# A change to a kernel

A Trainium2 kernel in Tile for eight cores. Each change is traced through the code before it is run; then its result is given, and at the end why.

## The inputs

From the reference program:

~~~python
D_MODEL = 2048
BATCH = 1
SEQ = 512
DEPTH = 1
NSA_WIDTH = D_MODEL // 2
GLA_WIDTH = D_MODEL - NSA_WIDTH
MIX_WIDTH = NSA_WIDTH + GLA_WIDTH
NSA_HEAD_DIM = 64
NSA_HEADS = NSA_WIDTH // NSA_HEAD_DIM
NSA_KV_HEADS = 4
NSA_Q_PER_KV = NSA_HEADS // NSA_KV_HEADS
CMP_BLOCK = 32
CMP_STRIDE = 16
SEL_BLOCK = 64
N_SEL = 16
WINDOW = 512
N_BRANCH = 3
GLA_HEADS = 4
GLA_DV = GLA_WIDTH // GLA_HEADS
GLA_DK = GLA_DV // 2
GLA_GATE_RANK = 16
GLA_GATE_NORM = 16.0
GLA_CHUNK = 64
N_GROUPS = 4
EXPERTS_PER_GROUP = 8
N_EXPERTS = N_GROUPS * EXPERTS_PER_GROUP
TOP_K = 2
EXPERT_FF = D_MODEL // 4
MOE_BLOCK = 128
EPS = 1e-6
NEG = -1e30
FORCE = 1e30
IN_SPLITS = (NSA_HEADS * NSA_HEAD_DIM,
             2 * N_BRANCH * NSA_KV_HEADS * NSA_HEAD_DIM,
             N_BRANCH * NSA_HEADS,
             GLA_HEADS * GLA_DK,
             GLA_HEADS * GLA_DK,
             GLA_HEADS * GLA_DV,
             GLA_HEADS * GLA_DV,
             GLA_GATE_RANK)
~~~

The reference program's inputs, by name, type and shape, before any split over the cores:

~~~text
x: bfloat16 [1, 512, 2048]
c: bfloat16 [1, 2048]
w_ada: bfloat16 [1, 2048, 12288]
b_ada: bfloat16 [1, 12288]
norm1_w: bfloat16 [1, 2048]
w_in: bfloat16 [1, 2048, 5696]
cmp_pos_k: bfloat16 [1, 32, 64]
cmp_w1_k: bfloat16 [1, 2048, 64]
cmp_w2_k: bfloat16 [1, 64, 64]
cmp_pos_v: bfloat16 [1, 32, 64]
cmp_w1_v: bfloat16 [1, 2048, 64]
cmp_w2_v: bfloat16 [1, 64, 64]
gla_w_gate2: bfloat16 [1, 16, 512]
gla_b_gate: bfloat16 [1, 512]
gla_norm_w: bfloat16 [1, 256]
w_out: bfloat16 [1, 2048, 2048]
norm2_w: bfloat16 [1, 2048]
w_router_group: bfloat16 [1, 2048, 4]
b_router_group: bfloat16 [1, 4]
w_router_expert: bfloat16 [1, 2048, 32]
b_router_expert: bfloat16 [1, 32]
w_expert_gate: bfloat16 [1, 32, 2048, 512]
w_expert_up: bfloat16 [1, 32, 2048, 512]
w_expert_down: bfloat16 [1, 32, 512, 2048]
norm_f_w: bfloat16 [2048]
~~~

## The kernel

This version passes the check below. Parts that the changes do not touch are left out, as marked.

~~~python
import numpy as np
import ml_dtypes
from contextlib import ExitStack
from concourse import mybir, bass
AX = ("core_a", "core_b", "hbm")
BF = mybir.dt.bfloat16
F16 = mybir.dt.float16
F32 = mybir.dt.float32
I32 = mybir.dt.int32
AF = mybir.ActivationFunctionType
OP = mybir.AluOpType
X = mybir.AxisListType.X
DUMP = None
def input_shard_spec():
    return {
        "x": (None, AX, None),
        "w_expert_gate": (None, AX, None, None),
        "w_expert_up": (None, AX, None, None),
        "w_expert_down": (None, AX, None, None),
    }
def _consts():
    p = np.arange(128)
    ident = np.eye(128)
    cmask = np.where(p[None, :] > p[:, None], -1e30, 0.0)
    t = p[:, None] + 128 * np.arange(4)[None, :]
    n = np.arange(32)
    ok = (16 * n[None, None, :] + 31 <= t[:, :, None]) & (n[None, None, :] < 31)
    cm = np.where(ok, 0.0, -1e30).reshape(128, 128)
    cb = np.concatenate([ident, np.ones((128, 128)), cmask, cm], 1).astype(ml_dtypes.bfloat16)
    tri = ((p[:, None] % 64) < (p[None, :] % 64)).astype(np.float32)
    tid = 64 * np.arange(8)[None, :] + (p[:, None] % 64)
    ch = np.concatenate([ident, np.broadcast_to(np.arange(512), (128, 512)), tri, np.ones((128, 128)), tid], 1).astype(np.float16)
# ... lines 33 to 48 left out
    kpos = np.broadcast_to(np.tile(np.arange(512), 2), (2, 1024)).astype(np.float16)
    ccen = np.broadcast_to(16 * n + 15.5, (2, 32)).astype(np.float16)
    psel = np.zeros((8, 8, 128), np.float32)
    for c in range(8):
        for r in range(8):
            if r // 2 == c // 2:
                psel[c, r, :] = 1.0
    return cb, ch, cf, slope, kpos, ccen, psel
def kernel(tc, ins, outs):
    nc = tc.nc
    V, S, T, G = nc.vector, nc.scalar, nc.tensor, nc.gpsimd
# ... lines 60 to 69 left out
    def dump(name, ap):
        if DUMP is not None:
            DUMP(nc, name, ap)
    loads = []
    def load(o, i, depth=3, eng=None):
        d = (eng or nc.sync).dma_start(out=o, in_=i)
        if depth and len(loads) >= depth:
            tc.add_manual_dep(d.ins, loads[-depth].ins.name,
                              mybir.DependencyInfo(mybir.DependencyClass.Sync, mybir.DependencyReason.DATA), reason="throttle")
        loads.append(d)
        return d
    def after_(d, prev):
        tc.add_manual_dep(d.ins, prev.ins.name,
                          mybir.DependencyInfo(mybir.DependencyClass.Sync, mybir.DependencyReason.DATA), reason="order")
    with ExitStack() as es:
        P = es.enter_context(tc.sbuf_pool(name="sb", bufs=1))
        PP = es.enter_context(tc.psum_pool(name="ps", bufs=1))
        cnt = [0]
        def sb(shape, dt, name, tag=None, bufs=1):
            cnt[0] += 1
            return P.tile(shape, dt, name=name, tag=tag or f"u_{name}", bufs=bufs)
        def ps(shape, dt=F32, tag="b", name=None):
            cnt[0] += 1
            return PP.tile(shape, dt, name=f"p{cnt[0]}", tag=tag, bufs=6 if tag == "b" else 2)
        ET = mybir.EngineType
        es.enter_context(tc.manual_schedule(engines={ET.PE, ET.SP}))
        pid = nc.sync.partition_id()
        pidv = nc.vector.partition_id()
        S.preload_act_table_set("natural_log_exp_and_others")
# ... lines 99 to 101 left out
        cb = sb([128, 512], BF, "cb")
        nc.sync.dma_start(out=cin[:], in_=ins["c"][0, :].rearrange("(p k) -> p k", k=16))
        nc.sync.dma_start(out=cb[:], in_=d_cb[:, :])
        nc.sync.dma_start(out=xs[:], in_=ins["x"][0])
        cf = sb([128, 128 + 64 + 4 + 4 + 128], F32, "cf")
        nc.sync.dma_start(out=vecs[0:96, :], in_=ins["b_ada"][0, :].rearrange("(v p) -> v p", p=128))
        nc.sync.dma_start(out=vecs[96:112, :], in_=ins["norm1_w"][0, :].rearrange("(v p) -> v p", p=128))
        nc.sync.dma_start(out=vecs[112:128, :], in_=ins["norm2_w"][0, :].rearrange("(v p) -> v p", p=128))
        nc.sync.dma_start(out=cf[:], in_=d_cf[:, :])
        wada = ins["w_ada"][0].rearrange("(p k) n -> p k n", k=16)
        wa = {}
        def load_ada(v, depth=3):
            if v in (2, 3):
                if 2 not in wa:
                    wz = sb([128, 2, 16, 256], BF, "wa23", tag="z16")
                    wa[2], wa[3] = wz[:, 0, :, :], wz[:, 1, :, :]
            else:
                wa[v] = sb([128, 16, 256], BF, f"wa{v}", tag="e1g", bufs=2)[:]
            for kk in range(2):
                load(wa[v][:, 8 * kk:8 * kk + 8, :], wada[:, 8 * kk:8 * kk + 8, ds(pid * 256 + v * 2048, 256)], depth=depth)
# ... lines 122 to 125 left out
        WA = sb([128, 16, 512], BF, "winA", tag="x0")
        WB = sb([128, 16, 536], BF, "winB", tag="x1")
# ... lines 128 to 147 left out
        KC = sb([66, 32], F16, "KC")
# ... lines 149 to 167 left out
        identb, onesb, maskb, cmaskb = cb[:, 0:128], cb[:, 128:256], cb[:, 256:384], cb[:, 384:512]
# ... lines 169 to 173 left out
        m2s = sb([128, 8], F32, "m2s")
        m2r = sb([128, 8, 8], F32, "m2r")
# ... lines 176 to 178 left out
        ssr = sb([8, 512], F32, "ssr")
        g8 = [list(range(8))]
        cc = es1 = tc.collective(replica_groups=g8, shared_outs=[m1r[:], m2r[:], ssr[:]] + [t[:] for t in hr], sems=7)
        ctx1 = ExitStack()
        cc = ctx1.enter_context(es1)
        sems = list(cc.sems)
        def ag(c_, dst, src, sem, pat="R p f -> S p R f"):
            return c_.remote_dma_broadcast_einops(dst, src, remote_sem=sem, repeat=pat)
        t16 = sb([128, 16], F32, "t16")
        sc16 = sb([128, 16], F16, "sc16")
        V.tensor_scalar(out=t16[:], in0=cin[:], scalar1=-60.0, scalar2=None, op0=OP.max)
        S.activation(out=t16[:], in_=t16[:], func=AF.Exp, scale=-1.0)
        V.tensor_scalar(out=t16[:], in0=t16[:], scalar1=1.0, scalar2=None, op0=OP.add)
        V.reciprocal(out=t16[:], in_=t16[:])
        V.tensor_tensor(out=sc16[:], in0=t16[:], in1=cin[:], op=OP.mult)
        def gemv(pm, col, v):
            for j in range(2):
                for k in range(16):
                    T.matmul(pm[:, col + j:col + j + 1], lhsT=wa[v][:, k, j * 128:(j + 1) * 128], rhs=sc16[:, k:k + 1],
                             start=(k == 0), stop=(k == 15))
# ... lines 199 to 204 left out
        S.activation(out=sq[:], in_=xT[:], func=AF.Square)
# ... lines 206 to 209 left out
        S.activation(out=rst[:], in_=pms[:, 0:64], func=AF.Ln, scale=1.0 / 2048, bias=epsc)
        S.activation(out=rst[:], in_=rst[:], func=AF.Exp, scale=-0.5)
        xnr = rst[:].unsqueeze(1).to_broadcast([128, 4, 64])
        ii = []
        def send_x(i):
            V.tensor_tensor(out=hs[i], in0=xT[:, 4 * i:4 * i + 4, :], in1=xnr, op=OP.mult)
            ii.append(ag(cc, hr[i][:].rearrange("p r k t -> p r (k t)"), hs[i].rearrange("p k t -> p (k t)"), sems[1 + i]))
# ... lines 217 to 226 left out
        i0 = ag(cc, m1r[:], m1s[:], sems[0])
        send_x(2)
        send_x(3)
        cc.wait_inc(sems[0], i0, acquire=[m1r[:]])
        mv = sb([128, 6, 16], F32, "mv")
        def fin_mod(dst_v, r, col):
            V.tensor_tensor(out=mv[:, dst_v, :].rearrange("p (r j) -> p r j", j=2), in0=r[:, :, col:col + 2],
                            in1=vt[:, dst_v * 16:(dst_v + 1) * 16].rearrange("p (r j) -> p r j", j=2), op=OP.add)
# ... lines 235 to 237 left out
        V.scalar_tensor_tensor(out=s1[:], in0=mv[:, 1, :], scalar=1.0, in1=vt[:, 96:112], op0=OP.add, op1=OP.mult)
        for i in range(4):
            cc.wait_inc(sems[1 + i], ii[i], acquire=[hr[i][:]])
            for k in range(4):
                dt = 4 * i + k
# ... lines 243 to 272 left out
        def load_w(kind, e, src, lst, tl, after=None, depth=3):
            lst[e] = [None] * 16
            kk = 16 // len(tl)
            for a_, (tg_, nb) in enumerate(tl):
                t_ = sb([128, kk, 512], BF, f"w{kind}{e}_{a_}", tag=tg_, bufs=nb)
                for q_ in range(kk // 4):
                    k0 = kk * a_ + 4 * q_
                    d_ = load(t_[:, 4 * q_:4 * q_ + 4, :], src[e].rearrange("(k p) f -> p k f", p=128)[:, k0:k0 + 4, :], depth=depth)
                    if after is not None:
                        after_(d_, after)
                for q_ in range(kk):
                    lst[e][kk * a_ + q_] = (t_, q_)
        def load_e(e, tags, depth=3):
            for (kind, src, lst) in (("g", wge, wgt), ("u", wue, wup)):
                load_w(kind, e, src, lst, tags[kind], depth=depth)
        load_e(0, {"g": [("e0g", 1)], "u": [("e0u", 1)]})
        tt_src = [(WA, 0), (WA, 128), (WA, 256), (WA, 384), (WB, 0), (WB, 128)]
        def projT(b, n=1):
            w, o = tt_src[b]
            pt = ps([128, 512])
            for k in range(16):
                T.matmul(pt[:], lhsT=w[:, k, o:o + 128], rhs=hr[k // 4][:, :, k % 4, :], start=(k == 0), stop=(k == 15))
                if n > 1 and k % (16 // n) == 16 // n - 1 and k < 15:
                    yield None
            yield pt
        q32 = sb([128, 512], F32, "q32", tag="g0")
        k32 = sb([128, 512], F32, "k32", tag="g1")
        sog = sb([128, 512], F16, "sog")
        kcx = sb([128, 16 + 512 + 16], F16, "kcvc", tag="kcvc")
        kcvc = kcx[:, 16:528]
        vn = sb([128, 4, 256], F16, "vn", tag="vn")
# ... lines 304 to 307 left out
        V.tensor_scalar(out=Qa[0:64, 0, :], in0=pq[0:64, :], scalar1=0.125, scalar2=None, op0=OP.mult)
        V.tensor_scalar(out=Qa[0:64, 1, :], in0=pq[64:128, :], scalar1=0.125, scalar2=None, op0=OP.mult)
        (pks,) = projT(1)
        S.activation(out=Ka[0:64, 0, :], in_=pks[0:64, :], func=AF.Copy)
        V.tensor_copy(Ka[0:64, 1, :], pks[64:128, :])
        (pgq,) = projT(2)
        S.activation(out=q32[:], in_=pgq[:], func=AF.Copy, scale=128.0 ** -0.5)
        for tt in range(4):
# ... lines 316 to 325 left out
        for tt in range(4):
            T.transpose(plr[:, tt * 128:(tt + 1) * 128], lrn[:, tt, :], identh)
        V.tensor_copy(lrT[:], plr[:])
        bg = sb([128, 2], F32, "bg")
# ... lines 330 to 333 left out
        V.tensor_scalar(out=gsg[:], in0=gate[:], scalar1=-60.0, scalar2=None, op0=OP.max)
        S.activation(out=gsg[:], in_=gsg[:], func=AF.Exp, scale=-1.0)
        V.tensor_scalar(out=gsg[:], in0=gsg[:], scalar1=1.0, scalar2=None, op0=OP.add)
        V.reciprocal(out=gate[:], in_=gsg[:])
        zb = sb([128, 512], F32, "zb", tag="g2")
        V.tensor_scalar(out=zb[:], in0=pz[:], scalar1=bg[:, 0:1], scalar2=None, op0=OP.add)
        na = sb([128, 512], F32, "na", tag="g3")
        V.scalar_tensor_tensor(out=na[:], in0=zb[:], scalar=-1.0, in1=zb[:], op0=OP.mult, op1=OP.min)
        S.activation(out=na[:], in_=na[:], func=AF.Exp)
        S.activation(out=na[:], in_=na[:], func=AF.Ln, bias=onec)
        V.scalar_tensor_tensor(out=zb[:], in0=zb[:], scalar=0.0, in1=na[:], op0=OP.min, op1=OP.subtract)
# ... lines 345 to 353 left out
        V.tensor_tensor(out=dcy[:], in0=g3[:, :, 63], in1=Gst[:], op=OP.subtract)
        S.activation(out=dcy[:], in_=dcy[:], func=AF.Exp, scale=1.0 / 16)
        ref = sb([128, 16], F32, "ref")
        V.tensor_copy(ref[:], g4[:, :, 16])
        D = sb([128, 16, 32], F32, "D", tag="g2")
        V.tensor_tensor(out=D[:], in0=g4, in1=ref[:].unsqueeze(2).to_broadcast([128, 16, 32]), op=OP.subtract)
        V.tensor_scalar(out=D[:], in0=D[:], scalar1=38.0 * 16, scalar2=-38.0 * 16, op0=OP.min, op1=OP.max)
        units = [(h, b, qt) for h in range(2) for b in range(2) for qt in range(4)]
        PT = {}
# ... lines 363 to 377 left out
        def trans(u_, pe):
            h, b, qt = u_
            if (h, b) not in PT:
                PT[(h, b)] = sb([128, 4, 512], F16, "PT", tag="PT", bufs=2)
            pt = ps([128, 4, 128], F16)
            for kt in range(qt + 1):
                T.transpose(pt[:, kt, :], pe[:, kt * 128:(kt + 1) * 128], identh)
            S.activation(out=PT[(h, b)][:, 0:qt + 1, qt * 128:(qt + 1) * 128], in_=pt[:, 0:qt + 1, :], func=AF.Copy)
        def pvmm(h, b):
            for kt in range(4):
                T.matmul(pP[64 * h:64 * h + 64, 128 * kt:512], lhsT=vn[:, kt, 64 * b:64 * b + 64], rhs=PT[(h, b)][:, kt, 128 * kt:512],
                         start=(b == 0 and kt == 0), stop=True, skip_group_check=True)
# ... lines 390 to 411 left out
        def filler():
            alt_ = 0
            for pgk in projT(3, 4):
                alt_ = 1 - alt_
                yield alt_
            S.activation(out=k32[:], in_=pgk[:], func=AF.Copy)
            E1 = sb([128, 512], F32, "E1", tag="g3")
            D2 = D[:].rearrange("p a b -> p (a b)")
            S.activation(out=E1[:], in_=D2, func=AF.Exp, scale=1.0 / 16)
            qt_ = sb([128, 512], F32, "qt_", tag="g5")
            V.tensor_tensor(out=qt_[:], in0=q32[:], in1=E1[:], op=OP.mult)
            E2 = sb([128, 512], F32, "E2", tag="g3")
            S.activation(out=E2[:], in_=D2, func=AF.Exp, scale=-1.0 / 16)
            KA = sb([128, 8, 2, 64], F32, "KA", tag="g6")
# ... lines 426 to 431 left out
            r2 = ref[:].rearrange("p (c s) -> p c s", s=2)
            g5 = Gc[:].rearrange("p (c s t) -> p c s t", s=2, t=32)
            V.tensor_tensor(out=D1[:], in0=r2[:, :, 1:2].to_broadcast([128, 8, 32]), in1=g5[:, :, 0, :], op=OP.subtract)
            S.activation(out=D1[:], in_=D1[:], func=AF.Exp, scale=1.0 / 16)
            V.tensor_tensor(out=KA[:, :, 1, 0:32], in0=k4[:, :, 0, :], in1=D1[:], op=OP.mult)
            Dq = sb([128, 8, 64], F32, "Dq", tag="g3")
            G.tensor_tensor(out=Dq[:], in0=g3, in1=Gst[:].unsqueeze(2).to_broadcast([128, 8, 64]), op=OP.subtract)
            S.activation(out=Dq[:], in_=Dq[:], func=AF.Exp, scale=1.0 / 16)
            qg = sb([128, 512], F16, "qg")
            V.scalar_tensor_tensor(out=qg[:], in0=q32[:], scalar=16.0, in1=Dq[:].rearrange("p a b -> p (a b)"), op0=OP.mult, op1=OP.mult)
            Dk = sb([128, 8, 64], F32, "Dk", tag="g2")
            G.tensor_tensor(out=Dk[:], in0=g3[:, :, 63:64].to_broadcast([128, 8, 64]), in1=g3, op=OP.subtract)
# ... lines 444 to 446 left out
            for pkcvc in projT(5, 4):
                alt_ = 1 - alt_
                yield alt_
            S.activation(out=kcvc, in_=pkcvc[:], func=AF.Copy)
            pA = ps([64, 8, 64])
            for c in range(8):
                for s_ in range(2):
                    T.matmul(pA[:, c, 32 * s_:32 * s_ + 32], lhsT=KA[:, c, s_, :], rhs=qt_[:, 64 * c + 32 * s_:64 * c + 32 * s_ + 32],
                             start=True, stop=True, skip_group_check=True)
            yield 1
            A16 = sb([128, 4, 128], F16, "A16", tag="A16")
            G.memset(A16[:], 0.0)
            pA4 = pA[:].rearrange("p (c two) t -> p c two t", two=2)
            czb = czf[0:64, :].unsqueeze(1).to_broadcast([64, 4, 64])
            V.tensor_tensor(out=A16[0:64, :, 0:64], in0=pA4[:, :, 0, :], in1=czb, op=OP.mult)
            V.tensor_tensor(out=A16[64:128, :, 64:128], in0=pA4[:, :, 1, :], in1=czb, op=OP.mult)
            pkd = ps([128, 4, 128], F16)
            for tt in range(4):
                T.transpose(pkd[:, tt, :], kd[:, tt * 128:(tt + 1) * 128], identh)
            kdn = sb([128, 4, 128], F16, "kdn", tag="k2")
            S.activation(out=kdn[:], in_=pkd[:], func=AF.Copy)
            ppT = ps([128, 32], BF)
# ... lines 469 to 474 left out
            for l in range(32):
                n0 = l // 16
                for (ph, lo) in ((phk, 0), (phv, 64)):
                    T.matmul(ph[:, n0:n0 + 32], lhsT=W1[lo:lo + 64, l, :], rhs=kv16[lo:lo + 64, 2 * n0:2 * n0 + 32, l % 16],
                             start=(l == 0), stop=(l == 31), skip_group_check=True)
                if l % 16 == 15 and l < 31:
                    yield 1
            yield 1
            hb = sb([64, 2, 2], F32, "hb")
            V.memset(hid[:], 0.0)
# ... lines 485 to 497 left out
            for pog in projT(4, 4):
                alt_ = 1 - alt_
                yield alt_
            th = sb([128, 512], F32, "th", tag="g3")
            V.tensor_scalar(out=th[:], in0=pog[:], scalar1=-60.0, scalar2=None, op0=OP.max)
            S.activation(out=th[:], in_=th[:], func=AF.Exp, scale=-1.0)
            S.activation(out=th[:], in_=th[:], func=AF.Ln, bias=onec)
            S.activation(out=th[:], in_=th[:], func=AF.Exp, scale=-1.0)
            V.tensor_tensor(out=sog[:], in0=th[:], in1=pog[:], op=OP.mult)
            pU = [ps([128, 4, 128]), ps([128, 4, 128])]
            for c in range(7):
                lo = 64 * (c % 2)
                T.matmul(pU[c % 2][:, c // 2, :], lhsT=kdn[lo:lo + 64, c // 2, :], rhs=vn[lo:lo + 64, c // 2, 128:256],
                         start=True, stop=True, skip_group_check=True)
            U0 = sb([128, 4, 128], F16, "U0", tag="k1")
            U1 = sb([128, 4, 128], F16, "U1", tag="kcvc")
            S.activation(out=U0[:], in_=pU[0][:], func=AF.Copy)
            V.tensor_copy(U1[:, 0:3, :], pU[1][:, 0:3, :])
            Us = [U0, U1]
            S32 = [sb([128, 128], F32, "S32", tag="S32", bufs=2) for _ in range(2)]
            S16 = sb([128, 8, 128], F16, "S16", tag="S16")
            prev = None
            for c in range(7):
                cur = S32[c % 2]
                if prev is None:
                    V.tensor_copy(cur[:], U0[:, 0, :])
                else:
                    V.scalar_tensor_tensor(out=cur[:], in0=prev[:], scalar=dcy[:, c:c + 1], in1=Us[c % 2][:, c // 2, :], op0=OP.mult, op1=OP.add)
                S.activation(out=S16[:, c + 1, :], in_=cur[:], func=AF.Copy)
                prev = cur
            yield 1
            pm2 = ps([128, 8], tag="l")
            for v in range(2, 6):
                gemv(pm2, 2 * (v - 2), v)
                if v % 2:
                    yield 1
            V.tensor_copy(m2s[:], pm2[:])
            i0 = ag(cc, m2r[:], m2s[:], sems[5])
            cc.wait_inc(sems[5], i0, acquire=[m2r[:]])
            yield 1
            pO = ps([128, 512], tag="l")
            for tt in range(4):
                T.matmul(pO[:, 128 * tt:128 * tt + 128], lhsT=vn[:, tt, 128:256], rhs=A16[:, tt, :], start=(tt == 0), stop=True, skip_group_check=True)
            for c in range(1, 8):
                T.matmul(pO[:, 64 * c:64 * c + 64], lhsT=S16[:, c, :], rhs=qg[:, 64 * c:64 * c + 64],
                         start=False, stop=True, skip_group_check=True)
            og_sq = sb([128, 512], BF, "ogsq", tag="k2")
            S.activation(out=og_sq[:], in_=pO[:], func=AF.Square)
            pss = ps([1, 512])
            T.matmul(pss[:], lhsT=onesb[:, 0:1], rhs=og_sq[:], start=True, stop=True)
            sss = sb([1, 512], F32, "sss", tag="g5")
            V.tensor_copy(sss[:], pss[:])
            i0 = ag(cc, ssr[:], sss[:], sems[6], pat="R p f -> S (R p) f")
            cc.wait_inc(sems[6], i0, acquire=[ssr[:]])
            onw = sb([128, 512], F32, "onw", tag="g0")
            V.scalar_tensor_tensor(out=onw[:], in0=pO[:], scalar=bg[:, 1:2], in1=sog[:], op0=OP.mult, op1=OP.mult)
            pkc = ps([64, 512])
            T.matmul(pkc[:, 0:32], lhsT=W2[:, 0, :], rhs=gh[:, 0, :], start=True, stop=True)
            T.matmul(pkc[0:32, 64:128], lhsT=gh[:, 1, :], rhs=W2[:, 1, :], start=True, stop=True, skip_group_check=True)
            vc = sb([32, 64], F16, "vc")
            V.tensor_scalar(out=KC[0:64, :], in0=pkc[:, 0:32], scalar1=1.0, scalar2=None, op0=OP.mult)
            V.tensor_scalar(out=vc[:], in0=pkc[0:32, 64:128], scalar1=1.0, scalar2=None, op0=OP.mult)
            yield 1
            psc = ps([128, 8, 32])
            for h in range(2):
                for qt in range(4):
                    i = h * 4 + qt
                    T.matmul(psc[:, i, :], lhsT=Qa[:, h, qt * 128:(qt + 1) * 128], rhs=KC[:], start=True, stop=False, skip_group_check=True)
                    T.matmul(psc[:, i, :], lhsT=identb, rhs=cmaskb[:, qt * 32:qt * 32 + 32], start=False, stop=True, skip_group_check=True)
            mxc = sb([128, 8], F32, "mxc")
            V.tensor_reduce(out=mxc[:], in_=psc[:], axis=X, op=OP.max)
            ec = sb([128, 8, 32], F32, "ec", tag="k1")
            V.tensor_tensor(out=ec[:], in0=psc[:], in1=mxc[:].unsqueeze(2).to_broadcast([128, 8, 32]), op=OP.subtract)
            S.activation(out=ec[:], in_=ec[:], func=AF.Exp)
            dc = sb([128, 8], F32, "dc")
            V.tensor_reduce(out=dc[:], in_=ec[:], axis=X, op=OP.add)
            V.reciprocal(out=dc[:], in_=dc[:])
            dc3 = dc[:].rearrange("p (h q) -> p h q", h=2)
            V.tensor_tensor(out=dc3, in0=dc3, in1=rvf.unsqueeze(1).to_broadcast([128, 2, 4]), op=OP.mult)
            gv_ = gate[:].rearrange("p q (h b) -> p b h q", b=3)
            V.tensor_tensor(out=dc3, in0=dc3, in1=gv_[:, 0, :, :], op=OP.mult)
            pc16 = sb([128, 8, 32], F16, "pc16", tag="A16")
            V.tensor_tensor(out=pc16[:], in0=ec[:], in1=dc[:].unsqueeze(2).to_broadcast([128, 8, 32]), op=OP.mult)
            yield 1
            yield 1
            for v in range(2, 6):
                fin_mod(v, m2r, 2 * (v - 2))
            V.scalar_tensor_tensor(out=s2[:], in0=mv[:, 4, :], scalar=1.0, in1=vt[:, 112:128], op0=OP.add, op1=OP.mult)
            pcT = ps([32, 8, 128], F16)
            for i in range(8):
                T.transpose(pcT[:, i, :], pc16[:, i, :], identh)
            PTc = sb([32, 2, 512], F16, "PTc", tag="PTc")
            V.tensor_copy(PTc[:].rearrange("p h t -> p (h t)"), pcT[:].rearrange("p a b -> p (a b)"))
            yield 1
            for h in range(2):
                T.matmul(pP[64 * h:64 * h + 64, :], lhsT=vc[:], rhs=PTc[:, h, :], start=False, stop=True, skip_group_check=True)
            prs = ps([128, 512])
            T.matmul(prs[:], lhsT=psel[:], rhs=ssr[:], start=True, stop=True)
            rg = sb([128, 512], F32, "rg", tag="g1")
            S.activation(out=rg[:], in_=prs[:], func=AF.Ln, scale=1.0 / 256, bias=epsc)
            S.activation(out=rg[:], in_=rg[:], func=AF.Exp, scale=-0.5)
            box.append(V.tensor_tensor(out=mix[:, 1, :], in0=onw[:], in1=rg[:], op=OP.mult))
        mix = sb([128, 2, 512], F16, "mix", tag="mix")
        fl = filler()
        step(3)
        live = True
        while todo or pend or live:
            n_ = next(fl, -1)
            if n_ < 0:
                live = False
                n_ = 1
            step(n_)
# ... lines 610 to 618 left out
        ctx1 = ExitStack()
        cc = ctx1.enter_context(tc.collective(replica_groups=g8, shared_outs=[t[:] for t in a2r], sems=4))
        sems = list(cc.sems)
        S.activation(out=mix[:, 0, :], in_=pP[:], func=AF.Copy)
        dump("mix", mix[:])
# ... lines 624 to 626 left out
        def outp(i):
            for k in range(4):
# ... lines 629 to 634 left out
                if k % 2:
                    d_ = S.activation(out=o, in_=iv, func=AF.Copy, scale=mv[:, 2, dt:dt + 1])
                else:
                    V.tensor_scalar(out=o, in0=iv, scalar1=mv[:, 2, dt:dt + 1], scalar2=None, op0=OP.mult)
            incs.append(cc.remote_dma_broadcast_einops(a2r[i][:].rearrange("p r k t -> p r (k t)"), a2s[i].rearrange("p s k t -> p s (k t)"),
                                                       remote_sem=sems[i], rearrange="R p S f -> S p R f"))
            return d_
        def sums(i):
            cc.wait_inc(sems[i], incs[i], acquire=[a2r[i][:]])
            pt = ps([128, 4, 64], tag="l")
            for r in range(8):
                T.matmul(pt[:], lhsT=identh, rhs=a2r[i][:, r, :, :], start=(r == 0), stop=(r == 7))
            sl = slice(4 * i, 4 * i + 4)
            xv = x1T[:, sl, :]
            d_ = V.tensor_tensor(out=xv, in0=pt[:], in1=xT[:, sl, :], op=OP.add)
            S.activation(out=sq2[:, sl, :], in_=xv, func=AF.Square)
            V.tensor_tensor(out=x1s[:, sl, :], in0=xv, in1=s2[:, sl].unsqueeze(2).to_broadcast([128, 4, 64]), op=OP.mult)
            return d_
        def stat(i):
            for k in range(4):
                dt = 4 * i + k
                lo = 64 * (dt // 8)
                T.transpose(ph[lo:lo + 64, dt % 8, :], x1s[:, dt, :], identh)
                for lo in (0, 64):
                    T.matmul(pls[lo:lo + 64, 0:36], lhsT=x1s[:, dt, :], rhs=wr[:, dt, :], start=(dt == 0), stop=True, skip_group_check=True)
                    T.matmul(pls[lo:lo + 64, 40:41], lhsT=sq2[:, dt, :], rhs=onesb[:, 0:1], start=False, stop=True, skip_group_check=True)
        x1T = sb([128, 16, 64], F32, "x1T", tag="g6")
        x1s = sb([128, 16, 64], F16, "x1s", tag="PTc")
        sq2 = sb([128, 16, 64], BF, "sq2", tag="S16")
        mixn = box[0]
        outp(0)
# ... lines 666 to 673 left out
        for dt in range(16):
            T.matmul(pcst[:], lhsT=sh2h[:, dt:dt + 1].to_broadcast([128, 128]), rhs=wr[:, dt, :], start=(dt == 0), stop=False)
        T.matmul(pcst[:], lhsT=onesb[0:1, :], rhs=br[:], start=False, stop=True)
        V.tensor_copy(cst[:], pcst[:])
        sh2t = sb([128, 1024], F16, "sh2t", tag="g2")
        for i in range(2):
            pt = ps([128, 512])
            for hf in range(2):
# ... lines 682 to 685 left out
                T.matmul(pt[64 * hf:64 * hf + 64, :], lhsT=onesh[:, 0:64], rhs=dg[:].rearrange("p a b -> p (a b)"), start=True, stop=True,
                         skip_group_check=True)
            S.activation(out=sh2t[:, 512 * i:512 * (i + 1)], in_=pt[:], func=AF.Copy)
        ph = ps([128, 8, 128], F16)
# ... lines 690 to 704 left out
        fs = sb([128, 1024], BF, "fs", tag="mix")
        ctx2 = ExitStack()
        c2 = ctx2.enter_context(tc.collective(replica_groups=g8, shared_outs=[wall[:], h2c[:]], sems=3))
        sm = list(c2.sems)
        rs2 = sb([128, 1], F32, "rs2")
        S.activation(out=rs2[:], in_=pls[:, 40:41], func=AF.Ln, scale=1.0 / 2048, bias=epsc)
        S.activation(out=rs2[:], in_=rs2[:], func=AF.Exp, scale=-0.5)
        lg = sb([128, 36], F32, "lg")
        V.scalar_tensor_tensor(out=lg[:], in0=pls[:, 0:36], scalar=rs2[:], in1=cst[:], op0=OP.mult, op1=OP.add)
        phf = ph[:].rearrange("p a b -> p (a b)")
        gm = sb([128, 8], F32, "gm")
        V.tensor_reduce(out=gm[:, 0:1], in_=lg[:, 0:4], axis=X, op=OP.max, negate=True)
        gex = sb([128, 4], F32, "gex")
        S.activation(out=gex[:], in_=lg[:, 0:4], func=AF.Exp, bias=gm[:, 0:1], accum_out=gm[:, 1:2])
        gsel = sb([128, 4], F32, "gsel")
        V.tensor_scalar(out=gsel[:], in0=lg[:, 0:4], scalar1=gm[:, 0:1], scalar2=0.0, op0=OP.add, op1=OP.is_lt)
        elm = sb([128, 4, 8], F32, "elm")
        V.scalar_tensor_tensor(out=elm[:], in0=gsel[:].unsqueeze(2).to_broadcast([128, 4, 8]), scalar=-1e30,
                               in1=lg[:, 4:36].rearrange("p (g e) -> p g e", g=4), op0=OP.mult, op1=OP.add)
        elf = elm[:].rearrange("p g e -> p (g e)")
        m8 = sb([128, 8], F32, "m8")
        V.max(out=m8[:], in_=elf)
        V.tensor_scalar(out=gm[:, 2:3], in0=m8[:, 0:1], scalar1=-1.0, scalar2=None, op0=OP.mult)
        exw = sb([128, 32], F32, "exw")
        S.activation(out=exw[:], in_=elf, func=AF.Exp, bias=gm[:, 2:3])
        S.activation(out=gm[:, 3:4], in_=m8[:, 1:2], func=AF.Exp, bias=gm[:, 2:3])
        V.tensor_scalar(out=gm[:, 3:4], in0=gm[:, 3:4], scalar1=1.0, scalar2=gm[:, 1:2], op0=OP.add, op1=OP.mult)
        V.reciprocal(out=gm[:, 4:5], in_=gm[:, 3:4])
        x_ = V.scalar_tensor_tensor(out=exw[:], in0=elf, scalar=m8[:, 1:2], in1=exw[:], op0=OP.is_ge, op1=OP.mult)
        V.tensor_scalar(out=ws[:], in0=exw[:], scalar1=gm[:, 4:5], scalar2=None, op0=OP.mult)
# ... lines 735 to 737 left out
        for i in range(2):
# ... lines 739 to 741 left out
            ihs.append(ag(c2, h2a[i], h2s[i][:], sm[1 + i]))
        c2.wait_inc(sm[0], iw, acquire=[wall[:]])
        c2.wait_inc(sm[1], ihs[0], acquire=[h2a[0]])
        c2.wait_inc(sm[2], ihs[1], acquire=[h2a[1]])
        wm = sb([128, 8, 4], F16, "wm")
        w_ = V.tensor_copy(wm[:], wall[:, :, ds(pidv * 4, 4)])
# ... lines 748 to 753 left out
        V.tensor_scalar(out=mk[:], in0=wm[:], scalar1=0.0, scalar2=None, op0=OP.is_gt)
# ... lines 755 to 760 left out
        V.tensor_scalar(out=rk[:].rearrange("p a b -> p (a b)"), in0=mk[:].rearrange("p a b -> p (a b)"), scalar1=-1024.0, scalar2=1024.0, op0=OP.mult, op1=OP.add)
        V.tensor_tensor(out=rk[:], in0=prk[:], in1=rk[:], op=OP.add)
# ... lines 763 to 766 left out
        def select():
            selt = sb([128, 2, 8, 2, 64], F16, "selt", tag="t4b")
            sel.clear()
            for pr in range(2):
                sl_ = selt[:, pr, :, :, :]
                V.tensor_tensor(out=sl_, in0=rk[:, :, 2 * pr:2 * pr + 2].unsqueeze(3).to_broadcast([128, 8, 2, 64]),
                                in1=iota[:, 0:64].unsqueeze(1).unsqueeze(1).to_broadcast([128, 8, 2, 64]), op=OP.is_equal)
                sel.append(sl_.rearrange("p r e c -> p r (e c)"))
        select()
        xe = sb([128, 2, 16, 128], F16, "xe", tag="t8a")
        def gather(pr):
            for d in range(0, 8, 2):
                pa, pb = ps([128, 2, 128]), ps([128, 2, 128])
                for dd in range(2):
                    for r in range(8):
                        for (pt, lo) in ((pa, 0), (pb, 64)):
                            T.matmul(pt[:, dd, :], lhsT=h2a[(d + dd) // 4][lo:lo + 64, r, ((d + dd) % 4) * 128:((d + dd) % 4) * 128 + 128],
                                     rhs=sel[pr][lo:lo + 64, r, :], start=(r == 0), stop=(r == 7), skip_group_check=True)
                V.tensor_copy(xe[:, pr, d:d + 2, :], pa[:])
                S.activation(out=xe[:, pr, d + 8:d + 10, :], in_=pb[:], func=AF.Copy)
# ... lines 787 to 824 left out
        def gemm(pr, wt):
            pt = ps([128, 512])
            for k in range(16):
                for hf in range(2):
                    w, q_ = wt[2 * pr + hf][k]
                    T.matmul(pt[64 * hf:64 * hf + 64, :], lhsT=xe[:, pr, k, 64 * hf:64 * hf + 64], rhs=w[:, q_, :], start=(k == 0), stop=(k == 15),
                             skip_group_check=True)
            return pt
        def silu_a(pr, pg, sgm):
            V.tensor_scalar(out=sgm[:], in0=pg[:], scalar1=-60.0, scalar2=None, op0=OP.max)
            S.activation(out=sgm[:], in_=sgm[:], func=AF.Exp, scale=-1.0)
            S.activation(out=sgm[:], in_=sgm[:], func=AF.Ln, bias=onec)
            S.activation(out=sgm[:], in_=sgm[:], func=AF.Exp, scale=-1.0)
            V.tensor_tensor(out=sgm[:], in0=sgm[:], in1=pg[:], op=OP.mult)
        def act_t(pr, pu, sgm):
            a16 = sb([128, 512], F16, "a16", tag="pe", bufs=4)
            V.tensor_tensor(out=a16[:], in0=sgm[:], in1=pu[:], op=OP.mult)
            pt = ps([128, 4, 128], F16)
            for ft in range(4):
                T.transpose(pt[:, ft, :], a16[:, ft * 128:(ft + 1) * 128], identh)
            S.activation(out=aT[:, pr, :, :], in_=pt[:], func=AF.Copy)
# ... lines 846 to 849 left out
        silu_a(0, pg0, sg0)
        slotmap(sb([128, 2, 512], F16, "swt", tag="vn"))
        pu0 = gemm(0, wup)
        x1h = sb([128, 16, 64], F16, "x1h", tag="Qa")
        after_(V.tensor_copy(x1h[:], x1T[:]), w_)
        px1 = ps([128, 8, 128], F16)
        for dt in range(16):
            lo = 64 * (dt // 8)
            T.transpose(px1[lo:lo + 64, dt % 8, :], x1h[:, dt, :], identh)
        x1t = sb([128, 1024], F16, "x1t", tag="S16")
        S.activation(out=x1t[:], in_=px1[:].rearrange("p a b -> p (a b)"), func=AF.Copy)
        load_d(1)
# ... lines 862 to 880 left out
        yrv = [yrva[:, c, :, :] for c in range(4)]
        fr = sb([128, 8, 1024], BF, "fr", tag="x1")
        ysda = sb([128, 4, 8, 256], F16, "ysda", tag="x0")
        ysd = [ysda[:, c, :, :] for c in range(4)]
        ctx2 = ExitStack()
        c2 = ctx2.enter_context(tc.collective(replica_groups=g8, shared_outs=[yrva[:], fr[:]], sems=5))
        sm = list(c2.sems)
        x2 = sb([128, 1024], F32, "x2", tag="PT", bufs=2)
        ss = sb([128, 4], F32, "ss")
        junk = sb([128, 256], F32, "junk", tag="k2")
        incs = []
        def down_send(c, c_, yr_, yd_, sem):
            y = sb([128, 2, 512], F16, "y", tag=("g0", "g1")[c % 2])
            for pr in range(2):
                pt = ps([128, 512])
                for ft in range(4):
                    for hh in range(2):
                        for hf in range(2):
                            e = 2 * pr + hf
                            T.matmul(pt[64 * hf:64 * hf + 64, 256 * hh:256 * hh + 256], lhsT=aT[:, pr, ft, 64 * hf:64 * hf + 64], rhs=wdn[c][e][hh][:, ft, :],
                                     start=(ft == 0 and hh == 0), stop=(ft == 3 and hh == 1), skip_group_check=True)
                for hf in range(2):
                    V.tensor_tensor(out=y[:, pr, 256 * hf:256 * hf + 256], in0=pt[:, 256 * hf:256 * hf + 256],
                                    in1=g2b[:, 1024 * hf + 256 * c:1024 * hf + 256 * c + 256], op=OP.mult)
            for s2_ in range(4):
                pt = ps([128, 2, 256])
                for si in range(2):
                    s_ = 2 * s2_ + si
                    for pr in range(2):
                        for hf in range(2):
                            T.matmul(pt[64 * hf:64 * hf + 64, si, :], lhsT=swt[0][:, pr, 64 * s_:64 * s_ + 64], rhs=y[:, pr, 256 * hf:256 * hf + 256],
                                     start=(pr == 0), stop=(pr == 1), skip_group_check=True)
                if s2_ % 2:
                    V.tensor_copy(yd_[:, 2 * s2_:2 * s2_ + 2, :], pt[:])
                else:
                    S.activation(out=yd_[:, 2 * s2_:2 * s2_ + 2, :], in_=pt[:], func=AF.Copy)
            return c_.remote_dma_broadcast_einops(yr_, yd_, remote_sem=sem, rearrange="R p S f -> S p R f")
        def down(c):
            incs.append(down_send(c, c2, yrv[c], ysd[c], sm[c]))
            if c >= 1:
                c2.wait_inc(sm[c - 1], incs[c - 1], acquire=[yrv[c - 1]])
        def comb(c, yr_=None, base=None):
            yr_, base = (yrv[c], x1t) if yr_ is None else (yr_, base)
            pt = ps([128, 256])
            for r in range(8):
                T.matmul(pt[:], lhsT=identh, rhs=yr_[:, r, :], start=(r == 0), stop=(r == 7))
            xv = x2[:, 256 * c:256 * c + 256]
            V.tensor_tensor(out=xv, in0=pt[:], in1=base[:, 256 * c:256 * c + 256], op=OP.add)
            S.activation(out=junk[:], in_=xv, func=AF.Square, accum_out=ss[:, c:c + 1])
        down(0)
        down(1)
        down(2)
        comb(0)
        down(3)
        c2.wait_inc(sm[3], incs[3], acquire=[yrv[3]])
        comb(1)
        comb(2)
        comb(3)
        def finish(c_, sem, fr_):
            pf = ps([128, 4])
            T.matmul(pf[:], lhsT=pairf, rhs=ss[:], start=True, stop=True)
            rf = sb([128, 1], F32, "rf")
            V.tensor_reduce(out=rf[:], in_=pf[:], axis=X, op=OP.add)
            S.activation(out=rf[:], in_=rf[:], func=AF.Ln, scale=1.0 / 2048, bias=epsc)
            S.activation(out=rf[:], in_=rf[:], func=AF.Exp, scale=-0.5)
            V.scalar_tensor_tensor(out=fs[:], in0=x2[:], scalar=rf[:], in1=nf[:], op0=OP.mult, op1=OP.mult)
            i_f = ag(c_, fr_[:], fs[:], sem)
            c_.wait_inc(sem, i_f, acquire=[fr_[:]])
            ov = out[0].rearrange("(r t) d -> t r d", t=64)
            nc.sync.dma_start(out=ov[:, :, 0:1024], in_=fr_[0:64, :, :])
            nc.scalar.dma_start(out=ov[:, :, 1024:2048], in_=fr_[64:128, :, :])
        finish(c2, sm[4], fr)
        ctx2.close()
        mka = sb([64, 8, 32], F16, "mka", tag="k1")
        V.tensor_scalar(out=mka[:], in0=wall[0:64, :, :], scalar1=0.0, scalar2=None, op0=OP.is_gt)
        pcn = ps([128, 32])
        for r in range(8):
            T.matmul(pcn[:], lhsT=onesh[0:64, :], rhs=mka[:, r, :], start=(r == 0), stop=(r == 7))
        mxi = sb([1, 1], I32, "mxi")
        mxf = sb([1, 1], F32, "mxf")
        V.tensor_reduce(out=mxf[:], in_=pcn[0:1, :], axis=X, op=OP.max)
        V.tensor_copy(mxi[:], mxf[:])
        mxv = nc.values_load(mxi[0:1, 0:1], min_val=0, max_val=512, skip_runtime_bounds_check_because="a count of 512 tokens")
        def more_round():
            V.tensor_scalar(out=rk[:], in0=rk[:], scalar1=-64.0, scalar2=None, op0=OP.add)
            select()
            slotmap(sb([128, 2, 512], F16, "swt", tag="vn"))
            for pr in range(2):
                gather(pr)
            for pr in range(2):
                for e, tg in ((2 * pr, "e0g"), (2 * pr + 1, "e0u")):
                    load_w("g", e, wge, wgt, [(tg, 1)])
                load_w("u", 2 * pr, wue, wup, [("e1u", 1)])
                load_w("u", 2 * pr + 1, wue, wup, [(f"x2{i}", 1) for i in range(4)])
                sg_ = sb([128, 512], F32, "sgr", tag="g2")
                pg_ = gemm(pr, wgt)
                silu_a(pr, pg_, sg_)
                pu_ = gemm(pr, wup)
                act_t(pr, pu_, sg_)
            ya = sb([128, 4, 8, 256], F16, "yrvm", tag="z16")
            yd = sb([128, 4, 8, 256], F16, "ysdm", tag="x0")
            with tc.collective(replica_groups=g8, shared_outs=[ya[:]], sems=1) as c3:
                (rs_,) = c3.sems
                tot = 0
                for c in range(4):
                    load_d(c)
                    tot += down_send(c, c3, ya[:, c, :, :], yd[:, c, :, :], rs_)
                c3.wait_inc(rs_, tot, acquire=[ya[:]])
            for c in range(4):
                comb(c, ya[:, c, :, :], x2)
        with tc.If(mxv > 64):
            loads.clear()
            h2m = sb([128, 2, 8, 512], F16, "h2m", tag="x1")
            with tc.collective(replica_groups=g8, shared_outs=[h2m[:]], sems=1) as c3:
                (rs_,) = c3.sems
                tot = sum(ag(c3, h2m[:, i, :, :], h2s[i][:], rs_) for i in range(2))
                c3.wait_inc(rs_, tot, acquire=[h2m[:]])
            h2a[:] = [h2m[:, i, :, :] for i in range(2)]
            more_round()
            for r_ in range(2, 8):
                with tc.If(mxv > 64 + 64 * (r_ - 1)):
                    loads.clear()
                    more_round()
            loads.clear()
            frm = sb([128, 8, 1024], BF, "frm", tag="x1")
            with tc.collective(replica_groups=g8, shared_outs=[frm[:]], sems=1) as c3:
                finish(c3, c3.sems[0], frm)
~~~

## The check

Each version is built for the chip and then run in the instruction-level simulator with its race detector on. The run must end, and the outputs must be finite and agree with the reference within bounds. A version can fail by a data race, a semaphore race, a deadlock, NaN or inf, wrong values, a read of memory that it has not written, or a refusal by the build. The simulator fills memory that was never written with NaN and refuses most reads of bytes that still belong to an earlier tile. Tile gives a tile its slot at its first write; tiles of one tag take their slots in the order in which the code first writes them, while other ready work may be reordered; a deadlock over slots is found when the kernel is built. The race detector takes semaphore waits and drains, with what follows from them, as order. Queue order serves between TensorE's matmuls and transposes, except in the row-tile case below; on another engine it does not order a compute instruction's write after an earlier compute instruction's read, whatever the distance. It also counts as data races, when nothing orders them, two engines on one PSUM bank and 32-partition quadrant, reads included; two matmuls from different row tiles of one tiling mode into one bank and quadrant; and two Pool instructions in which different Q7 cores both read or both write the same 16 partitions, the cores being counted from each operand's start partition. A wait on an engine's compute instruction covers its earlier compute instructions. Most reads of SBUF or PSUM bytes last written under another tensor's name are refused, padding included.

## Change 1, to the kernel above

~~~diff
--- before.py
+++ after.py
@@ -2,6 +2,7 @@
 import ml_dtypes
 from contextlib import ExitStack
 from concourse import mybir, bass
+from concourse.replica_groups import get_dma_mask_from_physical, logical_to_physical_core_id
 AX = ("core_a", "core_b", "hbm")
 BF = mybir.dt.bfloat16
 F16 = mybir.dt.float16
@@ -526,31 +527,6 @@
                 S.activation(out=S16[:, c + 1, :], in_=cur[:], func=AF.Copy)
                 prev = cur
             yield 1
-            pm2 = ps([128, 8], tag="l")
-            for v in range(2, 6):
-                gemv(pm2, 2 * (v - 2), v)
-                if v % 2:
-                    yield 1
-            V.tensor_copy(m2s[:], pm2[:])
-            i0 = ag(cc, m2r[:], m2s[:], sems[5])
-            cc.wait_inc(sems[5], i0, acquire=[m2r[:]])
-            yield 1
-            pO = ps([128, 512], tag="l")
-            for tt in range(4):
-                T.matmul(pO[:, 128 * tt:128 * tt + 128], lhsT=vn[:, tt, 128:256], rhs=A16[:, tt, :], start=(tt == 0), stop=True, skip_group_check=True)
-            for c in range(1, 8):
-                T.matmul(pO[:, 64 * c:64 * c + 64], lhsT=S16[:, c, :], rhs=qg[:, 64 * c:64 * c + 64],
-                         start=False, stop=True, skip_group_check=True)
-            og_sq = sb([128, 512], BF, "ogsq", tag="k2")
-            S.activation(out=og_sq[:], in_=pO[:], func=AF.Square)
-            pss = ps([1, 512])
-            T.matmul(pss[:], lhsT=onesb[:, 0:1], rhs=og_sq[:], start=True, stop=True)
-            sss = sb([1, 512], F32, "sss", tag="g5")
-            V.tensor_copy(sss[:], pss[:])
-            i0 = ag(cc, ssr[:], sss[:], sems[6], pat="R p f -> S (R p) f")
-            cc.wait_inc(sems[6], i0, acquire=[ssr[:]])
-            onw = sb([128, 512], F32, "onw", tag="g0")
-            V.scalar_tensor_tensor(out=onw[:], in0=pO[:], scalar=bg[:, 1:2], in1=sog[:], op0=OP.mult, op1=OP.mult)
             pkc = ps([64, 512])
             T.matmul(pkc[:, 0:32], lhsT=W2[:, 0, :], rhs=gh[:, 0, :], start=True, stop=True)
             T.matmul(pkc[0:32, 64:128], lhsT=gh[:, 1, :], rhs=W2[:, 1, :], start=True, stop=True, skip_group_check=True)
@@ -578,7 +554,32 @@
             V.tensor_tensor(out=dc3, in0=dc3, in1=gv_[:, 0, :, :], op=OP.mult)
             pc16 = sb([128, 8, 32], F16, "pc16", tag="A16")
             V.tensor_tensor(out=pc16[:], in0=ec[:], in1=dc[:].unsqueeze(2).to_broadcast([128, 8, 32]), op=OP.mult)
+            pm2 = ps([128, 8], tag="l")
+            for v in range(2, 6):
+                gemv(pm2, 2 * (v - 2), v)
+                if v % 2:
+                    yield 1
+            V.tensor_copy(m2s[:], pm2[:])
+            i0 = ag(cc, m2r[:], m2s[:], sems[5])
+            cc.wait_inc(sems[5], i0, acquire=[m2r[:]])
             yield 1
+            pO = ps([128, 512], tag="l")
+            for tt in range(4):
+                T.matmul(pO[:, 128 * tt:128 * tt + 128], lhsT=vn[:, tt, 128:256], rhs=A16[:, tt, :], start=(tt == 0), stop=True, skip_group_check=True)
+            for c in range(1, 8):
+                T.matmul(pO[:, 64 * c:64 * c + 64], lhsT=S16[:, c, :], rhs=qg[:, 64 * c:64 * c + 64],
+                         start=False, stop=True, skip_group_check=True)
+            yield 1
+            og_sq = sb([128, 512], BF, "ogsq", tag="k2")
+            S.activation(out=og_sq[:], in_=pO[:], func=AF.Square)
+            pss = ps([1, 512])
+            T.matmul(pss[:], lhsT=onesb[:, 0:1], rhs=og_sq[:], start=True, stop=True)
+            sss = sb([1, 512], F32, "sss", tag="g5")
+            V.tensor_copy(sss[:], pss[:])
+            i0 = ag(cc, ssr[:], sss[:], sems[6], pat="R p f -> S (R p) f")
+            cc.wait_inc(sems[6], i0, acquire=[ssr[:]])
+            onw = sb([128, 512], F32, "onw", tag="g0")
+            V.scalar_tensor_tensor(out=onw[:], in0=pO[:], scalar=bg[:, 1:2], in1=sog[:], op0=OP.mult, op1=OP.mult)
             yield 1
             for v in range(2, 6):
                 fin_mod(v, m2r, 2 * (v - 2))
@@ -936,7 +937,7 @@
         comb(1)
         comb(2)
         comb(3)
-        def finish(c_, sem, fr_):
+        def finish(c_, sem, fr_, direct):
             pf = ps([128, 4])
             T.matmul(pf[:], lhsT=pairf, rhs=ss[:], start=True, stop=True)
             rf = sb([128, 1], F32, "rf")
@@ -944,12 +945,28 @@
             S.activation(out=rf[:], in_=rf[:], func=AF.Ln, scale=1.0 / 2048, bias=epsc)
             S.activation(out=rf[:], in_=rf[:], func=AF.Exp, scale=-0.5)
             V.scalar_tensor_tensor(out=fs[:], in0=x2[:], scalar=rf[:], in1=nf[:], op0=OP.mult, op1=OP.mult)
+            ov = out[0].rearrange("(r t) d -> t r d", t=64)
+            if direct:
+                nc.sync.dma_start(out=ov[:, 0, 0:1024], in_=fs[0:64, :])
+                nc.scalar.dma_start(out=ov[:, 0, 1024:2048], in_=fs[64:128, :])
+                for arm in tc.SwitchCoreId([ET.Pool, ET.SP, ET.Activation]):
+                    rank = arm.logical % 8
+                    node, chip = arm.pa.node_id, (arm.logical - rank) % 128
+                    phys = [logical_to_physical_core_id(chip + r, node) % 128 for r in range(8)]
+                    masks = [get_dma_mask_from_physical(p_, phys[0]) for p_ in phys]
+                    if rank:
+                        c_.remote_dma(fr_[:, rank, :], fs[:], remote_sem=sem, pid=phys[0] % 8, routing_id=arm.pa.rid,
+                                      dma_engine_mask=masks[rank])
+                    else:
+                        c_.wait_inc(sem, sum(bin(m_).count("1") for m_ in masks[1:]), acquire=[fr_[:]])
+                        nc.sync.dma_start(out=ov[:, 1:8, 0:1024], in_=fr_[0:64, 1:8, :])
+                        nc.scalar.dma_start(out=ov[:, 1:8, 1024:2048], in_=fr_[64:128, 1:8, :])
+                return
             i_f = ag(c_, fr_[:], fs[:], sem)
             c_.wait_inc(sem, i_f, acquire=[fr_[:]])
-            ov = out[0].rearrange("(r t) d -> t r d", t=64)
             nc.sync.dma_start(out=ov[:, :, 0:1024], in_=fr_[0:64, :, :])
             nc.scalar.dma_start(out=ov[:, :, 1024:2048], in_=fr_[64:128, :, :])
-        finish(c2, sm[4], fr)
+        finish(c2, sm[4], fr, True)
         ctx2.close()
         mka = sb([64, 8, 32], F16, "mka", tag="k1")
         V.tensor_scalar(out=mka[:], in0=wall[0:64, :, :], scalar1=0.0, scalar2=None, op0=OP.is_gt)
@@ -1004,4 +1021,4 @@
             loads.clear()
             frm = sb([128, 8, 1024], BF, "frm", tag="x1")
             with tc.collective(replica_groups=g8, shared_outs=[frm[:]], sems=1) as c3:
-                finish(c3, c3.sems[0], frm)
+                finish(c3, c3.sems[0], frm, False)
~~~

### Trace

1. Hunks in order.
 - Import: adds `get_dma_mask_from_physical` and `logical_to_physical_core_id`.
 - First filler hunk: removes the `pm2` gemv, the `m2s` send on `sems[5]`, `pO`, `og_sq`, `pss`, `sss`, the `ssr` send on `sems[6]` and `onw`. They touch PSUM tags `l` and `b` and SBUF tags `k2`, `g5`, `g0`.
 - Second filler hunk: puts them back after `pc16` (tag `A16`), with a `yield 1` between the `pO` matmuls and `og_sq`.
 - `finish` hunk: adds `direct`. Each core stores its own `fs` to `ov[:, 0, ...]`; ranks 1 to 7 send `fs` to slice `rank` of `fr_` on rank 0; rank 0 waits on `sem` and stores slices 1 to 7.
 - Call sites: the main call passes True, the one under `tc.If` passes False.

2. Yields. The old order after the state loop is 1, two in the gemv loop (v=3 and v=5), 1 after the `m2r` wait, 1 after `vc`, then 2 after `pc16` and 1 after `PTc`: 8. The new order is 1, 1 after `vc`, two in the gemv, 1 after the `m2r` wait, 1 after `pO`, 1 after `onw`, 1 after `PTc`: 8. The number of `step` calls is unchanged. The body of `step` is left out.

3. Does the moved read of `A16` meet `pc16` in the same slot? Tag `A16` has `bufs=1`. `A16` is written by `G.memset` and two `V.tensor_tensor`. `pc16` is now written in code before `T.matmul(pO..., rhs=A16[:, tt, :])`. The slot passes on only after every accessor of `A16`, so the `pc16` write waits for the four `pO` matmuls with tt=0 to 3. That makes an edge from PE to VectorE that runs against the code order, and a cycle is the question.

4. Follow the edge. PE is manually scheduled, so its order is `pkc`, `psc`, gemv v=2..5, `pO` (4 plus 7 matmuls), `pss`, `pcT`. The first PE reader of `pc16` is `T.transpose(pcT[:, i, :], pc16[:, i, :], identh)`, after `pO`. The operands of `pO` are `vn`, `A16`, `S16` and `qg`, all written before the `pkc` block. None comes from `pc16`.

5. The PSUM slot of `pO` can still depend on VectorE. Tag `l` has two slots; if a long-lived tile such as `pP` holds one (its allocation is left out), `pO` needs the slot of `pm2`, which is freed by `V.tensor_copy(m2s[:], pm2[:])`. That copy stands after `pc16` in code. VectorE is not in `engines={ET.PE, ET.SP}`, and the copy reads only `pm2`, so it is ready work that may go ahead of a write without a slot. The chain is gemv, `m2s` copy, `pO`, `A16` release, `pc16`, `pcT`; it has no cycle.

6. Inputs of the gemv in its later place. `wa[4]` and `wa[5]` sit in `e1g`, `wa[2]` and `wa[3]` in `z16`. PE work newly ahead of the gemv includes `pkc` and `psc`, needing `W2`, `gh`, `Qa`, `KC`, `identb` and `cmaskb`. A cycle would need one of those loads queued on SP behind a load that waits for an `e1g` or `z16` release. The loads of `W2` are in left-out lines; the printed lines show no such load. `KC` and `vc` are written from `pkc` before `psc` and the later `pP` matmuls read them.

7. The other moved tags.
 - `k1`: `ec` follows `U0`, whose readers are all in the state loop with c=0, 2, 4, 6, ahead of both blocks.
 - `k2`: `og_sq` follows `kdn`, read by the `pU` matmuls c=0..6.
 - `g5`: `sss` follows `qt_`, read by the `pA` matmuls.
 - `g0`: `onw` follows `q32`, last read by `qg`.
 - Later consumers: `m2r` is waited for before `fin_mod(v, m2r, ...)`, and `ssr` before `prs`. `onw` is written before `mix[:, 1, :]`.

8. The new `yield` while `pO` lives. Any `step` work runs with `pO` held in `l`. Its readers are `og_sq` on ScalarE and `onw` on VectorE; neither needs a PE instruction after the yield, since `onw` reads `bg` and `sog`. If `step` asked for an `l` tile, that tile would wait and then proceed. Accumulation in `pO` is all issued before the yield: tt=0 opens with `start=True`, which clears the bits of that bank, and the following matmuls overwrite fresh columns or add to written ones, as the Trainium skill gives it in its PSUM page. Two live tiles do not share a bank.

9. `finish`, the arms. With one group of eight, rank 0 gives `phys[0]`. Rank 1 writes `fr_[:, 1, :]`, rank 4 `fr_[:, 4, :]`, rank 7 `fr_[:, 7, :]`; each piece is [128, 1024] BF, matching `fs`. No two ranks share a slice. Rank 0 reads `fr_[..., 1:8, :]` only, so the unwritten slice 0 is never read; its rows come from `fs` directly. `ov[:, 0, 0:1024]` is [64, 1024], like `fs[0:64, :]`.

10. Semaphore count. Rank 0 waits for the popcounts of `masks[1:]` summed, and sender r uses `masks[r]`, computed from the same `phys` list. If each engine in a mask posts one increment, the total equals the seven sends exactly and no smaller set reaches it. The Trainium skill's DMA page says each participating engine's last descriptor is a strongly ordered +1, so the full count means landed data. That an explicit mask posts no filler increments is not shown. Other ranks get no increment and wait for none.

11. Are the bytes of `fr` on rank 0 free when a peer writes? `fr` is named in `shared_outs=[yrva[:], fr[:]]`, and the four exchanges of `down` run earlier in the same collective. The next user of tag `x1`, `h2m`, comes after `ctx2.close()`, and rank 0's stores of `fr_` are tracked reads of that tile.

12. Reuse of `fs`. The only later write is `finish(..., False)` under `tc.If`, behind `more_round` and new collectives. That path stores all of `ov` on every core, and the earlier stores to the same DRAM are tracked.

13. What does a core of rank 1 to 7 hold in `out`? It writes its own `fs` into the rows of r=0 and leaves rows 64 to 511 unwritten unless `mxv > 64`. If every core's copy were compared, unwritten NaN and wrong rows would show. The printed lines do not say which copy is read. The only exact result is gathered on rank 0, and a copy from rank 0 alone is complete: rows 0 to 63 from `fs`, the rest from `fr_`.

14. Weighing. The filler move has one inverted slot order, `A16` against `pc16`, closed by PE reading `pc16` only at `pcT` and by the free order of VectorE. The tail is consistent for rank 0. The riskiest new access is rank 0's read of `fr_[:, 1:8, :]`, closed by `c_.wait_inc(sem, sum(...), acquire=[fr_[:]])`. The remaining doubts are the partial outputs of the other cores, then a build deadlock over `A16`. The forecast is a pass with real doubt.

Verdict before the run: it passes the check (chance of passing: 62 in 100).

### Result

The version passed the check.

## Why change 1 passed

A near version read memory that it had not written, or went out of bounds:

~~~text
concourse.bass_interp.WorkerFailure: Worker process crashed during simulation: 2 (exit code 1), 3 (exit code 1), 4 (exit code 1), 5 (exit code 1), 6 (exit code 1), 7 (exit code 1), 8 (exit code 1)
Worker 2 raised RuntimeError: Attempt to read data for sbuf tensor fr_2197 (id: 206) accessed memory that's potentially conflicting with
- wu2_0_1316 (line 91, id: 140)
(The other workers' errors are in this exception's `raised`, and on stderr.)
~~~

From that version to this one:

~~~diff
--- before.py
+++ after.py
@@ -950,5 +950,5 @@
                 nc.sync.dma_start(out=ov[:, 0, 0:1024], in_=fs[0:64, :])
                 nc.scalar.dma_start(out=ov[:, 0, 1024:2048], in_=fs[64:128, :])
-                for arm in tc.SwitchCoreId([ET.Pool]):
+                for arm in tc.SwitchCoreId([ET.Pool, ET.SP, ET.Activation]):
                     rank = arm.logical % 8
                     node, chip = arm.pa.node_id, (arm.logical - rank) % 128
@@ -960,6 +960,6 @@
                     else:
                         c_.wait_inc(sem, sum(bin(m_).count("1") for m_ in masks[1:]), acquire=[fr_[:]])
-                nc.sync.dma_start(out=ov[:, 1:8, 0:1024], in_=fr_[0:64, 1:8, :])
-                nc.scalar.dma_start(out=ov[:, 1:8, 1024:2048], in_=fr_[64:128, 1:8, :])
+                        nc.sync.dma_start(out=ov[:, 1:8, 0:1024], in_=fr_[0:64, 1:8, :])
+                        nc.scalar.dma_start(out=ov[:, 1:8, 1024:2048], in_=fr_[64:128, 1:8, :])
                 return
             i_f = ag(c_, fr_[:], fs[:], sem)
~~~

The easiest place to break is `fr_` on the seven cores that receive nothing. Every `c_.remote_dma(fr_[:, rank, :], ...)` targets rank 0 (`pid=phys[0] % 8`), so on ranks 1 to 7 no instruction writes a byte of `fr`. It has tag `x1`, so its bytes there still belong to an earlier tile.

The near version issued both stores reading `fr_[0:64, 1:8, :]` and `fr_[64:128, 1:8, :]` after the switch, on every core. Workers 2 to 8 crashed, seven of eight. The printed error, worker 2's, names `fr_2197` over `wu2_0_1316`; the other six texts are not printed, and the missing worker 1 is likely rank 0.

In this version the two stores stand inside the `else:` arm, so only rank 0 executes them. `tc.SwitchCoreId([ET.Pool, ET.SP, ET.Activation])` takes in the engines issuing them, SP and Activation. There, `c_.wait_inc(..., acquire=[fr_[:]])` holds the reads until all seven slices have landed. Slice 0 is never read; those rows come from `fs`.

The deciding rule, that most reads of bytes last written under another tensor's name are refused, comes from the check's text and the message. The wait alone does not protect: the near version had it too.

On a chip. No chip run of this version is shown, and a pass in the simulator leaves that open.

The trace in hindsight. The forecast was right. Step 9 decided it: "Rank 0 reads `fr_[..., 1:8, :]` only". It never asks whether the other ranks read `fr_`, and step 14 credits the `wait_inc`, which the failing near version also had; the arm is what matters.

Step 10 is false in "Other ranks get no increment and wait for none": the join pads the other arms up to rank 0's total, and the kernel's end waits for every announced count.

Step 5 guessed at who holds tag `l`, and step 6 rested on left-out loads; step 8 left `step` open. The pass settles that the `A16` order builds, that the mask count is met in the simulator, and that the check accepts what the other cores leave in `out`. Whether the `tc.If` path ran is not shown.

To carry over. When an all-core gather becomes a push to one core and nothing else writes the receive buffer, check that every read of it runs only on the core that receives, since elsewhere the slot still holds an earlier tile's bytes or bytes never written.
